# A change to a kernel

A Trainium2 kernel in Tile. Each change is traced through the code before it is run; then its result is given, and at the end why.

## The inputs

From the reference program:

~~~python
D_MODEL = 1024
BATCH = 1
SEQ = 256
DEPTH = 2
CHUNK = 64
SSD_HEAD_DIM = 64
SSD_WIDTH = D_MODEL // 2
SSD_HEADS = SSD_WIDTH // SSD_HEAD_DIM
SSD_GROUPS = 2
SSD_HPG = SSD_HEADS // SSD_GROUPS
SSD_STATE = 64
SSD_CONV = 4
SSD_XBC = SSD_WIDTH + 2 * SSD_GROUPS * SSD_STATE
RWKV_HEAD_DIM = 64
RWKV_WIDTH = D_MODEL // 4
RWKV_HEADS = RWKV_WIDTH // RWKV_HEAD_DIM
RWKV_DECAY_RANK = 32
RWKV_ICLR_RANK = 32
RWKV_GATE_RANK = 64
RWKV_SPLITS = [RWKV_WIDTH, RWKV_WIDTH, RWKV_WIDTH, RWKV_DECAY_RANK, RWKV_ICLR_RANK, RWKV_GATE_RANK]
RWKV_IN = sum(RWKV_SPLITS)
RWKV_GN_EPS = 64e-5
GLA_VALUE_DIM = 64
GLA_WIDTH = D_MODEL // 4
GLA_HEADS = GLA_WIDTH // GLA_VALUE_DIM
GLA_KEY_DIM = GLA_VALUE_DIM // 2
GLA_QK_WIDTH = GLA_HEADS * GLA_KEY_DIM
GLA_GATE_RANK = 16
GLA_GATE_TEMP = 16.0
MIX_WIDTH = SSD_WIDTH + RWKV_WIDTH + GLA_WIDTH
IN_SPLITS = [SSD_WIDTH, SSD_XBC, SSD_HEADS, RWKV_IN, GLA_QK_WIDTH, GLA_QK_WIDTH, GLA_WIDTH, GLA_WIDTH, GLA_GATE_RANK]
N_GROUPS = 4
~~~

The reference program's inputs, by name, type and shape:

~~~text
x: float32 [1, 256, 1024]
ln_in_g: float32 [1024]
ln_in_b: float32 [1024]
w_in: float32 [2, 1024, 2968]
ssd_conv_w: float32 [2, 4, 768]
ssd_conv_b: float32 [2, 768]
ssd_dt_bias: float32 [2, 8]
ssd_a_log: float32 [2, 8]
ssd_d: float32 [2, 8]
ssd_norm_g: float32 [2, 512]
rwkv_mu: float32 [2, 896]
rwkv_w0: float32 [2, 256]
rwkv_w2: float32 [2, 32, 256]
rwkv_a0: float32 [2, 256]
rwkv_a2: float32 [2, 32, 256]
rwkv_g2: float32 [2, 64, 256]
rwkv_k_k: float32 [2, 256]
rwkv_k_a: float32 [2, 256]
rwkv_r_k: float32 [2, 4, 64]
rwkv_ln_g: float32 [2, 256]
rwkv_ln_b: float32 [2, 256]
gla_w_a2: float32 [2, 16, 128]
gla_b_a: float32 [2, 128]
gla_norm_g: float32 [2, 256]
w_out: float32 [2, 1024, 1024]
ln1_g: float32 [2, 1024]
ln1_b: float32 [2, 1024]
moe_w_rg: float32 [2, 1024, 4]
moe_b_rg: float32 [2, 4]
moe_w_re: float32 [2, 1024, 32]
moe_b_re: float32 [2, 32]
moe_w_gate: float32 [2, 32, 1024, 512]
moe_w_up: float32 [2, 32, 1024, 512]
moe_w_down: float32 [2, 32, 512, 1024]
ln2_g: float32 [2, 1024]
ln2_b: float32 [2, 1024]
~~~

## The kernel

This version passes the check below. Parts that the changes do not touch are left out, as marked.

~~~python
import math
from contextlib import ExitStack, nullcontext
import concourse.bass as bass
import concourse.tile as tile
from concourse import mybir
from concourse.bass import ds
from concourse._compat import with_exitstack
F32 = mybir.dt.float32
F32R = mybir.dt.float32r
I32 = mybir.dt.int32
AF = mybir.ActivationFunctionType
OP = mybir.AluOpType
AX = mybir.AxisListType
L, T, D = 2, 256, 1024
N_IN = 2968
# ... lines 16 to 36 stand in the diff
            z1=(256, 256), gk=(2312, 128), gv=(2440, 256))
# ... lines 38 to 43 stand in the diff
SP = 2
FIRST = "lrq"
FT = "ddds"
Q2 = ("xxxx", "xxxx", "xxxx", "rrrr", "rrrr", "rrrr", "rrrr")
QT = ("rrrr",) * 4
# ... lines 49 to 52 left out
SUBV = 2
# ... lines 54 to 57 left out
for _n, _c in [("cw", 24), ("cb", 6), ("sng", 4), ("mu", 7), ("w0", 2), ("a0", 2), ("kk", 2),
               ("ka", 2), ("rk", 2), ("lng", 2), ("lnb", 2), ("ba", 1), ("gng", 2), ("D", 4),
               ("g1", 8), ("b1", 8), ("gx", 8), ("bx", 8)]:
# ... lines 61 to 76 left out
def hybrid_trunk(ctx, tc, x, w_in, w_sm, pp, sw, rows, w_r, lnv, cst, w_out,
                 w_gate, w_up, w_down, out, dbg=None, stages=None):
    nc = tc.nc
    const = ctx.enter_context(tc.tile_pool(name="const", bufs=1))
    ring = ctx.enter_context(tc.tile_pool(name="ring", bufs=NR))
    hring = ctx.enter_context(tc.tile_pool(name="hring", bufs=NH))
    wk = ctx.enter_context(tc.tile_pool(name="wk", bufs=1))
    sm = ctx.enter_context(tc.tile_pool(name="sm", bufs=SMB))
# ... lines 85 to 96 left out
    def ps(*shape, tag=None):
        t = tag or cur[0]
        t = "r" if t == "x" else t
        return shaped(psp.tile([128, 512], F32, tag="ps_" + t, name="ps", bufs=PB[t]), shape)
    def w512(*shape, name="w", tag=None):
        t = tag or cur[0]
        return shaped(wk.tile([128, 512], F32, tag="w_" + t, name=name, bufs=WB[t]), shape)
    def w256(*shape, name="w", tag=None):
        t = (tag or cur[0]) + "h"
        return shaped(wk.tile([128, 264], F32, tag="w_" + t, name=name, bufs=WB[t]), shape)
    def quarters(name, tag=None):
        return [[w512(512, name=name, tag=tag) for n in range(2)] for t in range(2)]
    def small(n, name, bufs=None, dt=F32):
        return sm.tile([128, n], dt, tag=name, name=name, bufs=bufs)
    mm = nc.tensor.matmul
# ... lines 112 to 117 left out
    def act(out, in_, func, **kw):
        i = nc.scalar.activation(out, in_, func, **kw)
        if func in tabs:
            chain_t(i)
        return i
    def tables(name):
        chain_t(nc.scalar.preload_act_table_set(name))
    def after(a, b):
        tc.add_manual_dep(a.ins, b.ins.name, mybir.DependencyInfo(mybir.DependencyClass.NoSync,
                                                                  mybir.DependencyReason.DATA), reason="order")
    V = nc.vector
    G = nc.gpsimd
    flat = lambda a: a.rearrange("p a b -> p (a b)")
# ... lines 131 to 144 left out
    ROWS = const.tile([128, L, 52], F32, name="ROWS")
    nc.sync.dma_start(out=C[:, 0:NC0], in_=cst[:, 0:NC0])
    nc.sync.dma_start(out=P, in_=pp.rearrange("l p n -> p l n"))
    def constants(l, i, k):
# ... lines 149 to 156 left out
        elif i == 2:
# ... lines 158 to 160 left out
            if l == 0:
                nc.sync.dma_start(out=ROWS, in_=bass.AP(tensor=rows.tensor, offset=rows.offset,
                                                        ap=[[0, 128], [52, L], [1, 52]]))
    def c(name, n=None, off=0):
        o = CC[name] + off
        return C[:, o:o + n]
    ident = c("ident", 128)
# ... lines 168 to 185 stand in the diff
                stats(h, t, n)
        stv = half.pop(t)[0]
# ... lines 188 to 194 stand in the diff
        mean, rstd, nm = norm_stats(h, t)
        V.scalar_tensor_tensor(nm, mean, -1.0, rstd, op0=OP.mult, op1=OP.mult)
        V.tensor_scalar(dst[t][0], h[t][0], mean, rstd, op0=OP.subtract, op1=OP.mult)
        act(dst[t][1], h[t][1], AF.Identity, scale=rstd, bias=nm)
    DP = const.tile([128, L, 25], F32, name="DP")
    def setup():
        for l in range(L):
            G.tensor_scalar(DP[:, l, 0:7], p_(l, "mu", 0, 7), -1.0, 1.0, op0=OP.mult, op1=OP.add)
            G.tensor_scalar(DP[:, l, 7:11], p_(l, "w0", 0, 4), 0.5, None, op0=OP.mult)
            G.tensor_scalar(DP[:, l, 11:13], p_(l, "ka", 0, 2), 0.5, None, op0=OP.mult)
            for o, n, k in ((15, "D", 4), (19, "sng", 4), (23, "gng", 2)):
                G.tensor_scalar(DP[:, l, o:o + k], p_(l, n, 0, k), 0.5, None, op0=OP.mult)
            G.tensor_scalar(DP[:, l, 13:15], p_(l, "ka", 0, 2), -0.5, 1.0, op0=OP.mult, op1=OP.add)
    last_x = [None, None]
    rows_gb = []
    def transposed(src, h, g, b, between):
        pt = [ps(2, 256, tag="rrrs"[kq]) for kq in range(4)]
# ... lines 212 to 216 left out
        o, hi, lo = ([w512(2, 256, name=n, tag=t) for kq in range(4)] for n, t in (("xT", "r"), ("xh", "x"), ("xl", "x")))
# ... lines 218 to 246 left out
    def bcast_rows():
# ... lines 248 to 253 left out
        for n in range(2):
            rows_gb.append([w512(512, name="lnv", tag="x") for i in range(2)])
            for i in range(2):
# ... lines 257 to 259 left out
                act(rows_gb[n][i], p, AF.Copy)
    def finish(h, rows):
        for t in range(2):
            mean, rstd, nm = norm_stats(h, t)
            for n in range(2):
                g, b = rows[n]
                o = w512(512, name="h")
                if t == 0 and n == 1:
                    V.scalar_tensor_tensor(nm, mean, -1.0, rstd, op0=OP.mult, op1=OP.mult)
                    act(o, h[t][n], AF.Identity, scale=rstd, bias=nm)
                    G.tensor_tensor(out=o, in0=o, in1=g, op=OP.mult)
                    G.tensor_tensor(out=o, in0=o, in1=b, op=OP.add)
                else:
# ... lines 273 to 280 stand in the diff
        n = w.shape[1:]
        hi = shaped(hring.tile([128, 1024], F32, tag="wh", name="whi"), n)
        i = act(hi.bitcast(F32R), w, AF.Copy)
        if last[0] is not None:
            after(i, last[0])
        last[0] = i
        nsub[0] += 1
        if eng is None:
            eng = G if nsub[0] % SUBV == 0 else V
        lo = shaped(hring.tile([128, 1024], F32, tag="wh", name="wlo"), n)
        eng.tensor_tensor(out=lo.bitcast(F32R), in0=w, in1=hi, op=OP.subtract)
        return hi.bitcast(F32R), lo.bitcast(F32R)
    def mm3(out, lhs, rhs, start, stop):
        mm(out, lhsT=lhs[0], rhs=rhs[0], start=start, stop=False)
        mm(out, lhsT=lhs[0], rhs=rhs[1], start=False, stop=False)
        mm(out, lhsT=lhs[1], rhs=rhs[0], start=False, stop=stop)
    def load_in(l, c0, n):
        v = slot()[:, 0:8 * n]
# ... lines 299 to 301 left out
    def blocks(l):
        r = []
        for ep in range(NE // 2):
            es = (2 * ep, 2 * ep + 1)
            r.append([w[l, e, i * 512:(i + 1) * 512, :] for w in (w_gate, w_up) for i in range(2) for e in es])
# ... lines 307 to 332 stand in the diff
        def __init__(self, l):
            self.w, self.wp, self.k = {}, {}, {}
# ... lines 335 to 342 stand in the diff
                nc.sync.dma_start(out=v, in_=w_out[l, i * 256:(i + 1) * 256, :].rearrange("(k p) c -> p k c", p=128))
                self.w[i] = v
            self.order = [(n, m) for n in self.w for m in range(1 if n == "gk" else 2)]
        def ahead(self, n, eng=None):
            while self.order and len(self.wp) < n:
                n_, m = self.order.pop(0)
                w = self.w[n_]
                self.wp[n_, m] = split(w[:, m] if isinstance(n_, int) else w[:, m * 4:(m + 1) * 4] if n_ == "gv"
                                       else w[:, :, m * 128:(m + 1) * 128], eng)
        def parts(self, nm, m):
            while (nm, m) not in self.wp:
                self.ahead(len(self.wp) + 1)
            r = self.wp.pop((nm, m))
            self.ahead(NA)
            return r
    def mixer(l, h, xT, gi, W):
# ... lines 359 to 364 left out
        at = {}
# ... lines 366 to 393 left out
        units = [(u, hs) for u in range(8) for hs in HS]
        def rwkv():
# ... lines 396 to 411 left out
            kk_ = w512(8, 64, name="kraw")
# ... lines 413 to 418 left out
            pw, pa, pg = ps(2, 256), ps(2, 256), ps(2, 256)
# ... lines 420 to 434 left out
            sq = w512(8, 64, name="sq")
# ... lines 436 to 442 left out
            ecw = w512(8, 64, name="ecw")
# ... lines 444 to 446 left out
            rn = w512(8, 64, name="rn")
# ... lines 448 to 456 left out
            AR = [w512(4, 2, 64, name="AR") for g in range(2)]
            bh = w512(8, 64, name="bh")
            V.tensor_tensor(out=bh, in0=kn, in1=ath.rearrange("p q (c t) -> p (q c) t", c=4), op=OP.mult)
            V.tensor_tensor(out=bh, in0=bh, in1=en, op=OP.mult)
            for g in range(2):
                us = slice(4 * g, 4 * g + 4)
# ... lines 463 to 466 left out
            aT = w512(8, 64, name="aT")
            Tm = w512(8, 64, name="Tm")
            TT = w512(8, 64, name="TT")
            X = w512(8, 64, name="X")
            rm0 = c("rmask", 64)[:, None, :].to_broadcast([128, 8, 64])
            lev = lambda s: W.k[1][:, None, 64 * s:64 * s + 64].to_broadcast([128, 8, 64])
            idb = id64[:, None, :].to_broadcast([128, 8, 64])
            lev1b = lev1T[:, None, :].to_broadcast([128, 8, 64])
            pb = ps(8, 64)
            for u, hs in units:
                mm(pb[hs, u, :], lhsT=AR[u // 4][hs, u % 4, 0, :], rhs=bh[hs, u, :])
            V.tensor_tensor(out=X, in0=pb, in1=lev(0), op=OP.mult)
            V.tensor_tensor(out=Tm, in0=X, in1=idb, op=OP.add)
            yield 1.6, 0
            pb = ps(8, 64)
            for u, hs in units:
                mm(pb[hs, u, :], lhsT=bh[hs, u, :], rhs=AR[u // 4][hs, u % 4, 0, :])
            V.tensor_tensor(out=aT, in0=pb, in1=rm0, op=OP.mult)
            V.tensor_tensor(out=TT, in0=aT, in1=lev1b, op=OP.mult)
            V.tensor_tensor(out=TT, in0=TT, in1=idb, op=OP.add)
            yield 1.6, 2
            kp = w512(8, 64, name="kp")
# ... lines 489 to 513 stand in the diff
                pb = ps(8, 64)
                for g in range(2):
                    V.tensor_tensor(out=AR[g][:, :, 1, :], in0=rr[:, 4 * g:4 * g + 4], in1=ecw[:, 4 * g:4 * g + 4],
                                    op=OP.mult)
# ... lines 518 to 548 stand in the diff
                                           op0=OP.mult, op1=OP.mult)
                pbn = ps(8, 64)
                mm(pbn, lhsT=blk, rhs=rkk)
                V.tensor_tensor(out=vv, in0=pbn, in1=vv, op=OP.mult)
                lg = w512(8, 64, name="lg")
                for q in range(2):
                    V.tensor_scalar(q2(lg)[:, q], gr[:, q], p_(l, "lng", q), None, op0=OP.mult)
                    V.scalar_tensor_tensor(gr[:, q], q2(vv)[:, q], p_(l, "lnb", q), gr[:, q], op0=OP.add, op1=OP.mult)
                sh["lg"], sh["bg"] = lg, gr
# ... lines 558 to 609 stand in the diff
                sn = small(128, "sn", bufs=2).rearrange("p (q t) -> p q t", q=2)
                for q in range(2):
                    u = q * 4 + cc
                    for hs in HS:
                        mm(p[hs, q, :], lhsT=M0[hs, u, :], rhs=S[cc][hs, q, :])
                    V.scalar_tensor_tensor(sn[:, q], S[cc][:, q], ecw[:, u, 63:64], N[:, u, :], op0=OP.mult, op1=OP.add)
# ... lines 616 to 642 stand in the diff
            yield 0.9, 2
            sh["o2"] = gr
        def small_proj():
            pd = ps(256)
            for k in (0, 4):
                for j in range(2):
                    for g in range(4):
                        mm(pd[32 * g:32 * g + 32], lhsT=W.k["wsm"][:, k + g], rhs=xT[k + g][j].bitcast(F32),
# ... lines 651 to 655 left out
        def conv(p, j0):
            a = w512(2, 256, name="cv")
            for m in range(2):
                w = lambda k: p_(l, "cw", (j0 + m) * 4 + k)
                act(a[:, m], p[:, m], AF.Identity, scale=w(3), bias=p_(l, "cb", j0 + m))
# ... lines 661 to 700 left out
        def prep():
            pt = ps(2, 8)
# ... lines 703 to 730 left out
            pc, pr = ps(2, 8), ps(256)
# ... lines 732 to 758 left out
            for hd in range(4):
                hs = slice(hd * 32, hd * 32 + 32)
# ... lines 761 to 769 left out
        def ssd():
# ... lines 771 to 796 left out
            for i in range(4):
# ... lines 798 to 811 left out
                if i % 2 == 0:
                    py = ps(2, 256)
# ... lines 814 to 822 left out
        def ssd_out(g):
# ... lines 824 to 832 left out
            rn = w256(256, name="rn")
# ... lines 834 to 840 left out
        def linear():
# ... lines 842 to 874 left out
            sq = w512(2, 256, name="sq")
# ... lines 876 to 878 left out
        def linear_out():
            yield from need("D", "sq")
            yg, sq = sh["yg"], sh["sq"]
            p = ps(2, 256)
            mm(flat(p), lhsT=blk, rhs=flat(sq))
            rn = w512(2, 256, name="rn")
# ... lines 885 to 893 left out
        def out_proj(a, n0):
# ... lines 895 to 900 left out
            hi, lo = w512(2, 256, name="yh"), w512(2, 256, name="yl")
# ... lines 902 to 943 left out
        while streams:
# ... lines 945 to 958 left out
            if d is None:
# ... lines 960 to 964 left out
            q[3] = clock[0] + LS * d[1]
        cur[0] = "x"
        return [h[0], F[1]]
    def moe(l, src, early, WR):
        pl = [ps(36, tag="r") for t in range(2)]
        h, zT = quarters("h"), [[], []]
        g1, b1 = p_(l, "g1", 0, 8), p_(l, "b1", 0, 8)
        def turn(t):
            pT = [ps(4, 128, tag="sr"[n]) for n in range(2)]
            for n in range(2):
# ... lines 975 to 988 stand in the diff
        normalize(src, h, 0)
        pT = turn(0)
        logits(0, 0, pT[0])
        normalize(src, h, 1)
        logits(0, 1, pT[1])
        pT = turn(1)
        for n in range(2):
            last_l = logits(1, n, pT[n])
# ... lines 997 to 1005 stand in the diff
                act(zh[t][n].bitcast(F32R), h[t][n], AF.Copy)
                G.tensor_tensor(out=zl[t][n].bitcast(F32R), in0=h[t][n], in1=zh[t][n], op=OP.subtract)
        zp = [[[a.bitcast(F32R) for a in r] for r in z] for z in (zh, zl)]
        def first_max(v, u, n, off, nm):
            run = small(u * n, nm + "r").rearrange("p (u n) -> p u n", u=u)
            V.tensor_tensor_scan(flat(run), c("big", u * n, off), flat(v), -3e38, op0=OP.min, op1=OP.max)
            yield
            top = small(u * (n + 1), nm + "t").rearrange("p (u n) -> p u n", u=u)
            G.memset(top[:, :, 0:1], 0.0)
            V.tensor_tensor(out=top[:, :, 1:n + 1], in0=run, in1=run[:, :, n - 1:n].to_broadcast([128, u, n]), op=OP.is_equal)
            yield
            oh = small(u * n, nm + "o").rearrange("p (u n) -> p u n", u=u)
            V.tensor_tensor(out=oh, in0=top[:, :, 1:n + 1], in1=top[:, :, 0:n], op=OP.subtract)
            return run[:, :, n - 1], oh
        def group():
            gm, og = yield from first_max(lgG, 2, 4, 64, "g")
            ge = small(8, "ge").rearrange("p (t n) -> p t n", t=2)
            V.tensor_tensor(out=ge, in0=lgG, in1=gm[:, :, None].to_broadcast([128, 2, 4]), op=OP.subtract)
# ... lines 1024 to 1033 left out
        def experts():
            m1, o1 = yield from first_max(lgE, 8, 8, 0, "e")
# ... lines 1036 to 1041 left out
        while any(r is None for r in res):
# ... lines 1043 to 1048 left out
        (og, gww), (m1, o1, m2, o2) = res
        ou = og.rearrange("p t g -> p (t g)")[:, :, None].to_broadcast([128, 8, 8])
        SE = small(64, "SE").rearrange("p (u e) -> p u e", e=8)
        V.tensor_tensor(out=SE, in0=o1, in1=o2, op=OP.add)
        V.tensor_tensor(out=SE, in0=SE, in1=ou, op=OP.mult)
# ... lines 1054 to 1058 left out
        RM = small(64, "RM").rearrange("p (t n) -> p t n", t=2)
        V.scalar_tensor_tensor(RM.rearrange("p t n -> p (t n)"), pr, 1.0, SE, op0=OP.add, op1=OP.mult)
        def gates():
            q = small(8, "qv")
            V.tensor_tensor(out=q, in0=m2, in1=m1, op=OP.subtract)
            act(q, q, AF.Exp)
            w1 = small(8, "w1")
            V.tensor_scalar(w1, q, 1.0, None, op0=OP.add)
# ... lines 1067 to 1073 stand in the diff
            pn = ps(32)
            mm(pn, lhsT=ones, rhs=SE[:, 0:32], start=True, stop=False)
            mm(pn, lhsT=ones, rhs=SE[:, 32:64], start=False, stop=True)
            cnt = small(1, "cnt")
            V.tensor_reduce(out=cnt, in_=pn, axis=AX.X, op=OP.max)
# ... lines 1079 to 1105 stand in the diff
            v = [load_rows(next(srcs), next(kinds)) for j in range(2)]
            b = [next(srcs).rearrange("(k p) c -> p k c", p=128) for j in range(2)]
            t = [[None] * 4 for j in range(2)]
            for q in (0, 2, 1, 3):
                for j in range(2):
# ... lines 1111 to 1123 stand in the diff
                p = ps(2, 256, tag="rs"[kq % 2])
                for i in range(2):
                    k = kq * 2 + i
                    for t in range(2):
                        for a in range(2):
                            mm(p[:, i, :], lhsT=zp[a][t][k // 4][:, (k % 4) * 128:(k % 4 + 1) * 128],
                               rhs=oh[:, t].rearrange("p a b -> p (a b)"), start=(t + a == 0), stop=(t + a == 2))
                a = w512(2, 256, name="xg", tag="d")
                for i in range(2):
                    k = kq * 2 + i
                    if kq % 2:
                        act(a[:, i], p[:, i], AF.Identity, scale=g1[:, k:k + 1], bias=b1[:, k:k + 1])
                    else:
                        V.tensor_scalar(a[:, i], p[:, i], g1[:, k:k + 1], b1[:, k:k + 1], op0=OP.mult, op1=OP.add)
                xg.append(a)
        def up(ep, Wg, Wu):
# ... lines 1140 to 1160 left out
            pt = ps(4, 128)
# ... lines 1162 to 1166 left out
        def down(ep, Wd, hT, gT, gs):
            last = ep == NE // 2 - 1
            py = [None, None]
# ... lines 1170 to 1188 left out
        held = None
        for ep in range(NE // 2):
# ... lines 1191 to 1200 left out
            if ep == 0:
                GA, cnti = gates()
# ... lines 1203 to 1210 left out
    def overflow(l, zp, hs, RM, GA, cnti):
        v = nc.values_load(cnti[0:1, 0:1], min_val=0, max_val=T)
        with tc.If(v > CAP):
# ... lines 1214 to 1219 left out
            with tc.For_i(0, NE, 1) as e:
                for base in (64, 128, 192):
                    nb = 64
                    oh = w512(2, nb, name="soh", tag="d")
# ... lines 1224 to 1227 left out
                        V.tensor_scalar(oh[:, t], c("iota", 64), rs_[:, t:t + 1], None, op0=OP.is_equal)
# ... lines 1229 to 1240 left out
                    xg = w512(8, nb, name="sxg", tag="d")
                    for k in range(8):
                        V.tensor_scalar(xg[:, k], p[:, k], p_(l, "g1", k), p_(l, "b1", k), op0=OP.mult, op1=OP.add)
# ... lines 1244 to 1254 left out
                    pt = ps(4, nb)
# ... lines 1256 to 1259 left out
                    for n in range(2):
                        py = ps(512)
# ... lines 1262 to 1273 left out
                for a in (rov, gov):
                    tmp = small(62, "stmp").rearrange("p (t n) -> p t n", t=2)
                    V.tensor_copy(out=tmp, in_=a[:, :, 1:32])
                    V.tensor_copy(out=a[:, :, 0:31], in_=tmp)
            for t in range(2):
                stats(hs, t, 0)
    src, h, gi, W = xin, xin, 0, Weights(0)
    def between():
        if l > 0:
            W.ahead(WE, V)
    for l in range(L):
        xT = transposed(src, h, p_(l, "gx", 0, 8), p_(l, "bx", 0, 8), between)
        if l == 0:
            setup()
        last[0] = last_x[LX]
        F = mixer(l, h, xT, gi, W)
        if stages == "mixer":
# ... lines 1291 to 1297 stand in the diff
            W = Weights(l + 1)
            src, h, gi = acc, quarters("h"), 4 + 4 * l
    if stages is None:
        finish(acc, rows_gb)
# ... lines 1302 to 1359 left out
_ORDER = ["x", "w_in", "w_sm", "pp", "sw", "rows", "w_r", "lnv", "cst", "w_out", "w_gate", "w_up", "w_down"]
def kernel(**inputs):
# ... lines 1362 to 1367 left out
    args = [nc.dram_tensor(f"in_{n}_dram", arrays[n].shape, _mybir.dt.from_np(arrays[n].dtype),
                           kind="ExternalInput").ap() for n in _ORDER]
# ... lines 1370 to 1374 left out
~~~

## The check

Each version is built for the chip and then run in the instruction-level simulator with its race detector on. The run must end, and the outputs must be finite and agree with the reference within bounds. A version can fail by a data race, a semaphore race, a deadlock, NaN or inf, wrong values, a read of memory that it has not written, or a refusal by the build. The simulator fills memory that was never written with NaN and refuses most reads of bytes that still belong to an earlier tile. Tile gives a tile its slot at its first write; tiles of one tag take their slots in the order in which the code first writes them, while other ready work may be reordered; a deadlock over slots is found when the kernel is built.

## Change 1, to the kernel above

~~~diff
--- before.py
+++ after.py
@@ -16,21 +16,20 @@
 NE, FF = 32, 512
 CAP = 64
 NR = 5
-NM = 0
-AT = 3
 NH = 10
 PB = dict(r=3, d=3, s=2)
 WB = dict(x=13, r=27, d=9, s=7, sh=4)
 PRI = ("r", "side", "s", "g", "d")
-LS = 1.5
+LS = 2.0
 GO = 0
 CAP_R = 2.5
 KW = 1.0
 DL = 2.0
 NA = 3
 GR = 2
-PRE = ("xxxx", "xxxx", "rrrr", "rrrr", "rrrr")
-QUADS = ("rrrd", "ddds", "dsss", "xxxx", "xxxx", "rrrr", "rrrr", "rrrr")
+KINDS = ("xxxx", "xxxx", "rrrr", "rrrr", "rrrr", "R", "R", "R", "R", "R", "H", "H", "H", "H", "H",
+         "rrrd", "ddds", "dsss", "xxxx", "xxxx", "rrrr", "rrrr", "rrrr")
+ISSUE = ((5, 6, 0, 1, 7, 2, 3, 4, 8, 15, 9, 10, 11, 12, 13, 14, 16), (18, 20, 19, 21, 22))
 ZT = "r"
 ZZ = "r"
 COLS = dict(r=(1288, 256), v=(1800, 256), bc=(1024, 256), x0=(512, 256), x1=(768, 256), gg=(2696, 256), z0=(0, 256),
@@ -38,6 +37,7 @@
 ORDER = ("r", "v", "bc", "x0", "x1", "gk", "gv", "gg", "z0", "z1")
 OUTS = (0, 1, 2, 3)
 RA = (0, 0, 1, 1)
+RB_ = (0, 0, 0, 0)
 XG = (0, 1, 2)
 LX = 1
 WE = 1
@@ -168,18 +168,21 @@
     ones = c("ones", 128)
     strict = c("strict", 128)
     blk = c("blk", 128)
+    cen = c("cen", 128)
     eps_kk, eps_gn, eps_rms, eps_ln, one_c, mhalf = (c("eps", 1, i) for i in range(6))
     HS = [slice(0, 64), slice(64, 128)]
     def p_(l, name, i=0, n=1):
         o = PP[name] + i
         return P[:, l, o:o + n]
     SEL = const.tile([64, 8], F32, name="SEL")
-    half = {}
+    half, scaled = {}, [None]
     def stats(h, t, n):
         if t not in half:
             half[t] = small(2 * 6, "bst%d" % t).rearrange("p (c s) -> p c s", c=2), set()
         half[t][1].add(n)
-        V.bn_stats(out=half[t][0][:, n, :], in_=h[t][n])
+        i = V.bn_stats(out=half[t][0][:, n, :], in_=h[t][n])
+        if t and scaled[0] is not None:
+            after(i, scaled[0])
     def norm_stats(h, t):
         for n in range(2):
             if t not in half or n not in half[t][1]:
@@ -188,7 +191,8 @@
         mv = small(2, "bmv%d" % t)
         rs = small(3, "brs%d" % t)
         V.bn_aggr(out=mv, in_=flat(stv))
-        V.tensor_scalar(rs[:, 0:1], mv[:, 1:2], 1e-5, None, op0=OP.add)
+        i = V.tensor_scalar(rs[:, 0:1], mv[:, 1:2], 1e-5, None, op0=OP.add)
+        scaled[0] = None if t else i
         G.tensor_tensor(out=rs[:, 1:2], in0=rs[:, 0:1], in1=mhalf, op=OP.pow)
         return mv[:, 0:1], rs[:, 1:2], rs[:, 2:3]
     def normalize(h, dst, t):
@@ -273,8 +277,8 @@
                     V.scalar_tensor_tensor(o, h[t][n], mean, g, op0=OP.subtract, op1=OP.mult)
                     V.scalar_tensor_tensor(o, o, rstd, b, op0=OP.mult, op1=OP.add)
                 nc.sync.dma_start(out=out[0, t * 128:(t + 1) * 128, n * 512:(n + 1) * 512], in_=o)
-    def slot(tag="w", bufs=NR):
-        return ring.tile([128, 2048], F32, tag=tag, name="wslot", bufs=bufs)
+    def slot():
+        return ring.tile([128, 2048], F32, tag="w", name="wslot")
     nsub = [0]
     last = [None]
     def split(w, eng=None):
@@ -307,26 +311,33 @@
             r.append([w_down[l, e, i * 256:(i + 1) * 256, :] for i in range(2) for e in es])
         r[-3], r[-2] = r[-2], r[-3]
         return [b for g in r for b in g]
+    order = [None]
+    def fetch(out, in_):
+        i = nc.sync.dma_start(out=out, in_=in_)
+        if order[0]:
+            if order[0] is not True:
+                after(i, order[0])
+            order[0] = i
     def load_rows(src, kind):
         k, n = src.shape[0] // 128, src.shape[1]
         src = src.rearrange("(k p) c -> p k c", p=128)
-        if kind in "RM":
-            v = (slot() if kind == "R" else slot("wm", NM)).rearrange("p (k c) -> p k c", k=k)
-            nc.sync.dma_start(out=v, in_=src)
+        if kind == "R":
+            v = slot().rearrange("p (k c) -> p k c", k=k)
+            fetch(v, src)
             v = v.rearrange("p k c -> p (k c)")
             return [v[:, j * 512:(j + 1) * 512] for j in range(4)]
         if kind == "H":
             r = []
             for i in range(2):
                 v = hring.tile([128, 1024], F32, tag="wh", name="whalf")
-                nc.sync.dma_start(out=v.rearrange("p (k c) -> p k c", k=k // 2), in_=src[:, i * k // 2:(i + 1) * k // 2])
+                fetch(v.rearrange("p (k c) -> p k c", k=k // 2), src[:, i * k // 2:(i + 1) * k // 2])
                 r += [v[:, 0:512], v[:, 512:1024]]
             return r
         r = []
         for j in range(4):
             v = w512(512, name="wq", tag=kind[j])
             a, b = divmod(j * 512, n)
-            nc.sync.dma_start(out=v, in_=src[:, a, b:b + 512])
+            fetch(v, src[:, a, b:b + 512])
             r.append(v)
         return r
     class Weights:
@@ -335,8 +346,6 @@
             for i, (n, o, k) in enumerate([("lrq", 2056, 256), ("k", 1544, 256)] + [(n, *COLS[n]) for n in ORDER]):
                 v, k = load_in(l, o, k)
                 self.w[n] = v.rearrange("p (k c) -> p k c", k=8)
-                if i == AT - 1:
-                    self.early = [load_rows(b, "M") for b in blocks(l)[:NM]]
                 constants(l, i, self.k)
             for i in OUTS:
                 v = slot().rearrange("p (k c) -> p k c", k=2)
@@ -489,25 +498,19 @@
             V.tensor_tensor(out=kp, in0=kk_, in1=f.rearrange("p q (c t) -> p (q c) t", c=4), op=OP.mult)
             kh = w512(8, 64, name="kh")
             V.tensor_tensor(out=kh, in0=kp, in1=en, op=OP.mult)
-            BR = [w512(4, 2, 64, name="BR") for g in range(2)]
-            KR = [w512(4, 2, 64, name="KR") for g in range(2)]
-            rmask = c("rmask", 128)[:, None, :].to_broadcast([128, 4, 128])
-            rm1 = c("rmask", 64, 64)[:, None, :].to_broadcast([128, 4, 64])
-            def tok(src, dst, eng):
+            RB = [[w512(4, 2, 64, name="RB") for g in range(2)] for j in range(2)]
+            PV = [w512(8, 64, name="PV") for j in range(2)]
+            KR = w512(8, 64, name="KR")
+            AZ = [w512(4, 2, 64, name="AZ") for g in range(2)]
+            bc4 = lambda a, hs: a[hs][:, None, :].to_broadcast([64, 4, 64])
+            rm1 = c("rmask", 64, 64)
+            eend = ecw[:, :, 63:64].to_broadcast([128, 8, 64])
+            def side():
                 p = ps(8, 64)
                 for u, hs in units:
-                    mm(p[hs, u, :], lhsT=src(u)[hs], rhs=ident[hs, hs])
+                    mm(p[hs, u, :], lhsT=AR[u // 4][hs, u % 4, 0, :], rhs=ident[hs, hs])
                 for g in range(2):
-                    if eng:
-                        act(dst(g), p[:, 4 * g:4 * g + 4], AF.Copy)
-                    else:
-                        V.tensor_copy(out=dst(g), in_=p[:, 4 * g:4 * g + 4])
-            AZ = [w512(4, 2, 64, name="AZ") for g in range(2)]
-            Kt = w512(8, 64, name="Kt")
-            Vt = w512(8, 64, name="Vt")
-            eend = ecw[:, :, 63:64].to_broadcast([128, 8, 64])
-            def side():
-                tok(lambda u: AR[u // 4][:, u % 4, 0, :], lambda g: AZ[g][:, :, 0, :], 1)
+                    act(AZ[g][:, :, 0, :], p[:, 4 * g:4 * g + 4], AF.Copy)
                 yield 1.6, 0
                 yield from need("rr")
                 rr = sh["rr"]
@@ -518,31 +521,48 @@
                 for u, hs in units:
                     mm(pb[hs, u, :], lhsT=bh[hs, u, :], rhs=AR[u // 4][hs, u % 4, 1, :])
                 for g in range(2):
-                    V.tensor_tensor(out=BR[g][:, :, 1, :], in0=pb[:, 4 * g:4 * g + 4], in1=rm1, op=OP.mult)
+                    for j, hs in enumerate(HS):
+                        V.tensor_tensor(out=RB[j][g][hs, :, 1, :], in0=pb[hs, 4 * g:4 * g + 4], in1=bc4(rm1, hs), op=OP.mult)
                 G.tensor_tensor(out=bh, in0=bh, in1=eend, op=OP.mult)
                 yield 1.6, 1
                 for g in range(2):
-                    pk = ps(4, 128)
+                    us = slice(4 * g, 4 * g + 4)
+                    pk = ps(4, 2, 64)
                     for i in range(4):
-                        for hs in HS:
-                            mm(pk[hs, i, :], lhsT=kh[hs, g * 4 + i, :], rhs=flat(AR[g][hs, i]))
-                    V.tensor_tensor(out=KR[g].rearrange("p a b c -> p a (b c)"), in0=pk, in1=rmask, op=OP.mult)
+                        for j, hs in enumerate(HS):
+                            mm(flat(pk[HS[1 - j], i]), lhsT=kh[hs, g * 4 + i, :], rhs=flat(AR[g][hs, i]))
+                    V.tensor_tensor(out=KR[:, us], in0=pk[:, :, 0, :], in1=rm0[:, us], op=OP.mult)
+                    for j, hs in enumerate(HS):
+                        ht = HS[1 - j]
+                        V.tensor_tensor(out=RB[j][g][ht, :, 1, :], in0=pk[ht, :, 1, :], in1=bc4(rm1, ht), op=OP.mult)
                 G.tensor_tensor(out=kh, in0=kh, in1=eend, op=OP.mult)
                 yield 4, 1.5
-                tok(lambda u: bh[:, u, :], lambda g: BR[g][:, :, 0, :], 1)
-                yield 1.6, 0
                 yield from need("vv")
                 vv = sh["vv"]
-                tok(lambda u: vv[:, u, :], lambda g: Vt[:, 4 * g:4 * g + 4], 1)
+                p = ps(8, 64)
+                for u in range(8):
+                    for j, hs in enumerate(HS):
+                        mm(p[HS[1 - j], u, :], lhsT=vv[hs, u, :], rhs=cen[hs, hs])
+                for j in range(2):
+                    act(PV[j][HS[1 - j]], p[HS[1 - j]], AF.Copy)
                 yield 1.6, 1.2
                 p = ps(8, 64)
-                for u, hs in units:
-                    mm(p[hs, u, :], lhsT=KR[u // 4][hs, u % 4, 0, :], rhs=Vt[hs, u, :])
+                for u in range(8):
+                    for j, hs in enumerate(HS):
+                        ht = HS[1 - j]
+                        mm(p[hs, u, :], lhsT=KR[ht, u, :], rhs=PV[j][ht, u, :])
                 for g in range(2):
                     act(AZ[g][:, :, 1, :], p[:, 4 * g:4 * g + 4], AF.Copy)
                 yield 1.6, 1
-                tok(lambda u: kh[:, u, :], lambda g: Kt[:, 4 * g:4 * g + 4], 1)
-                yield 1.6, 1
+                for g in range(2):
+                    pt = [ps(4, 64) for j in range(2)]
+                    for i in range(4):
+                        for a, b in ((bh, 0), (kh, 1)):
+                            for j, hs in enumerate(HS):
+                                mm(pt[j][HS[(j + b) % 2], i, :], lhsT=a[hs, g * 4 + i, :], rhs=ident[hs, hs])
+                    for j in range(2):
+                        act(RB[j][g][:, :, 0, :], pt[j], AF.Copy)
+                    yield 1.6, 1
                 rkk = w512(8, 64, name="rkk")
                 for q in range(2):
                     V.scalar_tensor_tensor(q2(rkk)[:, q], q2(rr)[:, q], p_(l, "rk", q), q2(kp)[:, q],
@@ -558,52 +578,70 @@
                 yield 0.9, 2
                 sh["side"] = True
             streams.append(["side", "r", side(), clock[0]])
-            for s in range(1, 6):
+            for s in range(1, 5):
                 X = w512(8, 64, name="X")
                 p = ps(8, 64)
                 for u, hs in units:
                     mm(p[hs, u, :], lhsT=aT[hs, u, :], rhs=Tm[hs, u, :])
                 V.tensor_tensor(out=X, in0=p, in1=lev(s), op=OP.mult)
                 yield 1.6, 1
-                if s < 5:
-                    p1 = ps(8, 64)
-                    for u, hs in units:
-                        mm(p1[hs, u, :], lhsT=TT[hs, u, :], rhs=X[hs, u, :])
-                    V.tensor_tensor(out=Tm, in0=p1, in1=Tm, op=OP.add)
-                    yield 1.6, 0
+                p1 = ps(8, 64)
+                for u, hs in units:
+                    mm(p1[hs, u, :], lhsT=TT[hs, u, :], rhs=X[hs, u, :])
+                V.tensor_tensor(out=Tm, in0=p1, in1=Tm, op=OP.add)
+                yield 1.6, 0
                 p2 = ps(8, 64)
                 for u, hs in units:
                     mm(p2[hs, u, :], lhsT=X[hs, u, :], rhs=TT[hs, u, :])
                 V.tensor_tensor(out=TT, in0=p2, in1=TT, op=OP.add)
                 yield 1.6, 1
+            lo, hi = ([slice(b, b + 32) for b in o] for o in ((0, 64), (32, 96)))
+            X = w512(8, 64, name="X")
+            p = ps(8, 64)
+            for u in range(8):
+                for j in range(2):
+                    mm(p[hi[j], u, 0:32], lhsT=aT[lo[j], u, 32:64], rhs=Tm[lo[j], u, 0:32])
+            for j in range(2):
+                V.tensor_copy(out=X[hi[j], :, 0:32], in_=p[hi[j], :, 0:32])
+            yield 0.8, 1
+            p = ps(8, 64)
+            for u in range(8):
+                for j in range(2):
+                    mm(p[lo[j], u, 0:32], lhsT=X[hi[j], u, 0:32], rhs=TT[hi[j], u, 32:64])
+            for j in range(2):
+                V.tensor_copy(out=TT[lo[j], :, 32:64], in_=p[lo[j], :, 0:32])
+            yield 0.8, 1
             yield from need("side")
-            PQ = [w512(4, 2, 64, name="PQ") for g in range(2)]
+            PQ = w512(8, 64, name="PQ")
             for g in range(2):
-                p = ps(4, 128)
+                us = slice(4 * g, 4 * g + 4)
+                p = ps(4, 2, 64)
                 for i in range(4):
                     for hs in HS:
-                        mm(p[hs, i, :], lhsT=TT[hs, g * 4 + i, :], rhs=flat(AZ[g][hs, i]))
-                act(PQ[g].rearrange("p a b c -> p a (b c)"), p, AF.Copy)
+                        mm(flat(p[hs, i]), lhsT=TT[hs, g * 4 + i, :], rhs=flat(AZ[g][hs, i]))
+                copy = V.tensor_copy if g == 0 else lambda out, in_: act(out, in_, AF.Copy)
+                copy(out=PQ[:, us], in_=p[:, :, 0, :])
+                for j, hs in enumerate(HS):
+                    copy(out=PV[j][hs, us], in_=p[hs, :, 1, :])
             yield 2.3, 0.8
             GT = w512(8, 64, name="GT")
             M0 = w512(8, 64, name="M0")
             for g in range(2):
                 p = ps(4, 2, 64)
                 for i in range(4):
-                    for hs in HS:
-                        mm(flat(p[hs, i]), lhsT=PQ[g][hs, i, 0, :], rhs=flat(BR[g][hs, i]))
+                    for j, hs in enumerate(HS):
+                        mm(flat(p[hs, i]), lhsT=PQ[hs, g * 4 + i, :], rhs=flat(RB[j][g][hs, i]))
                 us = slice(4 * g, 4 * g + 4)
                 V.tensor_tensor(out=GT[:, us], in0=p[:, :, 1, :], in1=AR[g][:, :, 1, :], op=OP.add)
                 act(M0[:, us], p[:, :, 0, :], AF.Copy)
             yield 2.3, 0
             p = ps(8, 64)
-            for u, hs in units:
-                g, i = u // 4, u % 4
-                mm(p[hs, u, :], lhsT=BR[g][hs, i, 0, :], rhs=PQ[g][hs, i, 1, :], start=True, stop=False)
-                mm(p[hs, u, :], lhsT=Kt[hs, u, :], rhs=Vt[hs, u, :], start=False, stop=True)
+            for u in range(8):
+                for j, hs in enumerate(HS):
+                    mm(p[hs, u, :], lhsT=RB[j][u // 4][:, u % 4, 0, :], rhs=PV[j][:, u, :])
             N = w512(8, 64, name="N")
             act(N, p, AF.Copy)
-            yield 3.2, 1
+            yield 1.6, 1
             S = [None, N.rearrange("p (q c) t -> p q c t", q=2)[:, :, 0, :]]
             for cc in (1, 2):
                 p = ps(2, 64)
@@ -616,27 +654,24 @@
                 V.tensor_tensor(out=sn, in0=p, in1=sn, op=OP.add)
                 S.append(sn)
                 yield 0.5, 1
-            p = ps(8, 64)
-            for u, hs in units:
+            py = ps(8, 64)
+            for u in range(8):
                 g, cc = u // 4, u % 4
-                mm(p[hs, u, :], lhsT=PQ[g][hs, cc, 1, :], rhs=BR[g][hs, cc, 1, :], start=True, stop=False)
-                mm(p[hs, u, :], lhsT=Vt[hs, u, :], rhs=KR[g][hs, cc, 1, :], start=False, stop=(cc == 0))
-                if cc:
-                    mm(p[hs, u, :], lhsT=S[cc][hs, g, :], rhs=GT[hs, u, :], start=False, stop=True)
-            y = w512(8, 64, name="y")
-            act(y, p, AF.Copy)
-            yield 4.5, 0.8
-            pc = ps(8, 64)
-            mm(pc, lhsT=c("cen", 128), rhs=y)
+                for j, hs in enumerate(HS):
+                    mm(py[hs, u, :], lhsT=PV[j][:, u, :], rhs=RB[j][g][:, cc, 1, :], start=True, stop=(cc == 0))
+                for j, hs in enumerate(HS):
+                    if cc:
+                        mm(py[hs, u, :], lhsT=S[cc][hs, g, :], rhs=GT[hs, u, :], start=False, stop=True)
             sq = w512(8, 64, name="sq")
-            act(sq, pc, AF.Square)
-            yield 0.9, 0.8
+            act(sq, py, AF.Square)
+            yield 2.8, 0.8
             p = ps(8, 64)
             mm(p, lhsT=blk, rhs=sq)
             rn = w512(8, 64, name="rn")
             act(rn, p, AF.Ln, scale=1.0 / 64, bias=eps_gn)
             act(rn, rn, AF.Exp, scale=-0.5)
-            V.tensor_tensor(out=y, in0=pc, in1=rn, op=OP.mult)
+            y = w512(8, 64, name="y")
+            V.tensor_tensor(out=y, in0=py, in1=rn, op=OP.mult)
             V.tensor_tensor(out=y, in0=y, in1=sh["lg"], op=OP.mult)
             V.tensor_tensor(out=gr, in0=q2(y), in1=sh["bg"], op=OP.add)
             dump("yr", gr)
@@ -975,14 +1010,25 @@
                 for k in range(4):
                     nc.tensor.transpose(pT[n][:, k], h[t][n][:, k * 128:(k + 1) * 128], ident)
             return pT
+        pw = ps(36, tag="r")
+        for k in range(8):
+            mm(pw, lhsT=b1[:, k:k + 1].to_broadcast([128, 128]), rhs=WR[:, k, :], start=(k == 0), stop=(k == 7))
+        lb = small(36, "lb")
+        V.tensor_tensor(out=lb, in0=pw, in1=ROWS[:, l, 16:52], op=OP.add)
+        V.tensor_tensor(out=WR, in0=WR, in1=g1[:, :, None].to_broadcast([128, 8, 36]), op=OP.mult)
+        aid = c("aid", 128)
+        ag = [w512(4, 128, name="ag", tag="s") for n in range(2)]
+        for n in range(2):
+            G.tensor_tensor(out=ag[n], in0=aid[:, None, :].to_broadcast([128, 4, 128]),
+                            in1=g1[:, 4 * n:4 * n + 4, None].to_broadcast([128, 4, 128]), op=OP.mult)
+        acc = [[ps(512, tag="s" if t * n else "d") for n in range(2)] for t in range(2)]
         def logits(t, n, p):
             a = w512(4, 128, name="zT", tag=ZT)
+            if n:
+                V.tensor_copy(out=a, in_=p)
+            else:
+                act(a, p, AF.Copy)
             for k in range(4):
-                g, b = g1[:, 4 * n + k:4 * n + k + 1], b1[:, 4 * n + k:4 * n + k + 1]
-                if n:
-                    V.tensor_scalar(a[:, k], p[:, k], g, b, op0=OP.mult, op1=OP.add)
-                else:
-                    act(a[:, k], p[:, k], AF.Identity, scale=g, bias=b)
                 i = mm(pl[t], lhsT=a[:, k], rhs=WR[:, 4 * n + k, :], start=(n + k == 0), stop=(n * k == 3))
             zT[t].append(a)
             return i
@@ -997,9 +1043,9 @@
         lgG = small(8, "lgG").rearrange("p (t g) -> p t g", t=2)
         lgE = small(64, "lgE").rearrange("p (u e) -> p u e", e=8)
         for t in range(2):
-            V.tensor_tensor(out=lgG[:, t], in0=pl[t][:, 0:4], in1=ROWS[:, l, 16:20], op=OP.add)
+            V.tensor_tensor(out=lgG[:, t], in0=pl[t][:, 0:4], in1=lb[:, 0:4], op=OP.add)
             V.tensor_tensor(out=lgE[:, 4 * t:4 * t + 4].rearrange("p u e -> p (u e)"), in0=pl[t][:, 4:36],
-                            in1=ROWS[:, l, 20:52], op=OP.add)
+                            in1=lb[:, 4:36], op=OP.add)
         zh, zl = quarters("z", ZZ), quarters("z", ZZ)
         for t in range(2):
             for n in range(2):
@@ -1067,7 +1113,8 @@
             V.reciprocal(out=w1, in_=w1)
             V.tensor_tensor(out=w1, in0=w1, in1=gww.rearrange("p t g -> p (t g)"), op=OP.mult)
             V.tensor_tensor(out=q, in0=w1, in1=q, op=OP.mult)
-            V.tensor_tensor(out=o1, in0=o1, in1=w1[:, :, None].to_broadcast([128, 8, 8]), op=OP.mult)
+            i = V.tensor_tensor(out=o1, in0=o1, in1=w1[:, :, None].to_broadcast([128, 8, 8]), op=OP.mult)
+            after(i, oh_)
             V.tensor_tensor(out=o2, in0=o2, in1=q[:, :, None].to_broadcast([128, 8, 8]), op=OP.mult)
             GA = small(64, "GA").rearrange("p (u e) -> p u e", e=8)
             V.tensor_tensor(out=GA, in0=o1, in1=o2, op=OP.add)
@@ -1079,27 +1126,38 @@
             cnti = small(1, "cnti", dt=I32)
             V.tensor_copy(out=cnti, in_=cnt)
             return GA.rearrange("p (t g) e -> p t (g e)", t=2), cnti
-        acc = [[ps(512, tag="s" if t * n else "d") for n in range(2)] for t in range(2)]
         iota = c("iota", 64)[:, None, :].to_broadcast([128, 4, 64])
         srcs = iter(blocks(l)[len(early):])
         nb = 6 * NE - len(early)
-        kinds = ["R"] * NR + ["H"] * (NH // 2) + list(QUADS)
+        kinds = []
         rest = ["H"] * (NH // 2) + list(Q2)
         tail = ((["H"] * (NH // 2) + list(QT)) * 2)[:TAIL - 2] if l + 1 < L else []
         nb -= 2
         while len(kinds) < nb - len(tail):
-            kinds += ["M"] * NM + ["R"] * NR + rest
+            kinds += ["R"] * NR + rest
         kinds = iter(kinds[:nb - len(tail)] + tail)
         for t in range(2):
             for n in range(2):
                 for k in range(4):
-                    i = mm(acc[t][n][:, k * 128:(k + 1) * 128], lhsT=zT[t][n][:, k], rhs=c("aid", 128), start=(k == 0), stop=False)
+                    kk_ = 4 * n + k
+                    i = mm(acc[t][n][:, k * 128:(k + 1) * 128], lhsT=b1[:, kk_:kk_ + 1].to_broadcast([128, 128]), rhs=aid,
+                           start=(k == 0), stop=False)
+                    if RB_[2 * t + n]:
+                        after(i, last_l)
+                for k in range(4):
+                    i = mm(acc[t][n][:, k * 128:(k + 1) * 128], lhsT=zT[t][n][:, k], rhs=ag[n][:, k], start=False, stop=False)
                     if RA[2 * t + n]:
                         after(i, last_l)
+        for i in ISSUE[1]:
+            early[i] = load_rows(*early[i])
+        order[0] = None
+        def take():
+            b = early.pop(0) if early else (next(srcs), next(kinds))
+            return load_rows(*b) if type(b) is tuple else b
         def load(n):
             r = []
             for w in range(n):
-                v = [early.pop(0) if early else load_rows(next(srcs), next(kinds)) for i in range(4)]
+                v = [take() for i in range(4)]
                 r.append([[v[j], v[2 + j]] for j in range(2)])
             return r
         def load_last():
@@ -1111,13 +1169,13 @@
                     t[j][q] = w512(512, name="wq", tag="r")
                     nc.sync.dma_start(out=t[j][q], in_=b[j][:, q // 2, q % 2 * 512:q % 2 * 512 + 512])
             return [[v[j], t[j]] for j in range(2)]
-        xg, ohf, GA, cnti = [], None, None, None
+        xg, ohf, GA, cnti, oh_ = [], None, None, None, None
         def gather(ep):
-            nonlocal xg, ohf
+            nonlocal xg, ohf, oh_
             ohf = w512(2, 4, 64, name="oh", tag="d")
             oh = ohf.bitcast(F32R)
             for t in range(2):
-                V.tensor_tensor(out=oh[:, t], in0=iota,
+                oh_ = V.tensor_tensor(out=oh[:, t], in0=iota,
                                 in1=RM[:, t, 2 * ep:2 * ep + 4, None].to_broadcast([128, 4, 64]), op=OP.is_equal)
             xg = []
             for kq in range(4):
@@ -1291,7 +1349,9 @@
             break
         WR = w512(8, 36, name="WR", tag="x")
         nc.sync.dma_start(out=WR, in_=w_r[l].rearrange("(k p) c -> p k c", p=128))
-        early = W.early + [load_rows(b, k) for b, k in zip(blocks(l)[NM:], PRE)]
+        early, order[0] = list(zip(blocks(l), KINDS)), True
+        for i in ISSUE[0]:
+            early[i] = load_rows(*early[i])
         acc, zp, RM, GA, cnti = moe(l, F, early, WR)
         overflow(l, zp, acc, RM, GA, cnti)
         if l + 1 < L:
~~~

### Trace

1. Hunks in order.
 - Constants: NM, AT, PRE and QUADS leave; LS is 2.0; KINDS (23 entries), ISSUE and RB_ arrive.
 - `cen` alias. `scaled` gives ordering edges between Vector instructions of the statistics.
 - `slot()` keeps only tag "w". `fetch` chains weight DMAs on sync; `W.early` leaves.
 - rwkv/side: BR, KR pair, Kt, Vt become RB (4 tiles), PV (2), one KR; PSUM halves are crossed.
 - Level 5 of the inverse becomes two 32-row products; PQ shrinks to one tile; N and py use K=128; centering moves into V.
 - moe: pw, lb, WR scaled by g1, ag, bias matmuls into acc, acc created sooner.
 - gates: `after(i, oh_)`; early list holds tuples; `take()`.

2. Crossed halves, j=0. `mm(flat(pk[HS[1 - j], i]), lhsT=kh[hs...], rhs=flat(AR[g][hs, i]))` takes rows 0-63 and writes partitions 64-127; j=1 does the reverse. Could two row tiles meet in one bank × quadrant? Quadrants 2-3 get only row tile 0, quadrants 0-1 only row tile 64. The Trainium skill's PSUM page says different quadrants of one bank may be accessed together. The row position follows the operands and the column position the output, so each position is legal.

3. The `pt` pair puts both kinds of product in one tile, so it needs separate care. For bh (b=0) row tile j writes pt[j] at HS[j]; for kh (b=1) row tile j writes pt[j] at HS[1-j]. Bank pt[j] sees row tile j alone. All 128 partitions and all 4 columns blocks are written before `act(RB[j][g][:, :, 0, :], pt[j], AF.Copy)`. Both tiles can be held with PB r=3, and nothing they need waits on a further r bank.

4. Who fills RB, PV and KR? RB[j][g] slot 1: partitions HS[j] from pb, partitions HS[1-j] from pk; slot 0 from pt. PV[j]: HS[1-j] from the `cen` product, HS[j] from `copy(out=PV[j][hs, us]...)` for g=0 and 1, covering u 0-7. KR is whole after g=0,1, and KR[ht] holds head j. The product `lhsT=KR[ht, u, :], rhs=PV[j][ht, u, :]` pairs head j with head j's V and lands at hs. Every read finds written bytes. The rwkv stream reads them after `need("side")`.

5. Algebra of the centering. Before, y was a sum linear in V, then `cen` acted over the value dimension. Now V is multiplied by cen[hs, hs] as it is turned; Q, N, S and y are all linear in V on that axis, M0 and GT do not contain it. So py equals the old pc, assuming cen is block diagonal per 64, which its earlier use before a per-head `blk` mean implies (its data are left out). `vv` itself is uncentered for the `pbn` bonus, and `V.tensor_tensor(out=vv...)` comes later than the PE read.

6. K=128 sums. N for u, j: RB[j] slot 0 has bh^T at HS[j], kh^T at HS[1-j]; PV[j] has Q at HS[j] and V at HS[1-j]. That is the old two-term sum in one matmul. M0 and GT use `RB[j][g][hs, i]`, the bh and b parts only, matching the old BR.

7. py accumulation, u=1 (cc=1): j=0 with start on quadrants 0-1, j=1 with start on quadrants 2-3, then the two S products without start. Does the second start wipe the first group's bits? The Trainium skill's PSUM page makes the zero region bank × written quadrants, so it clears only 2-3. At u=2 start clears bits of finished columns. For u=0 and 4 nothing accumulates and S[0]=None is skipped. The old code never put j=1's start between; the quadrant rule still separates them.

8. Level 5. lo = 0-31, 64-95; hi = 32-63, 96-127. p[hi] = aT[lo,32:64]^T · Tm[lo,0:32] = A21·T11. Then p[lo] = X[hi]^T · TT[hi,32:64] = (T22·A21·T11)^T, placed in TT[lo, :, 32:64]. After levels 0-4 blocks have size 32 and that corner is zero, so a copy equals the old add. The mask lev(5) would only pick this block; its values are left out. Only X[hi, :, 0:32] is written and only that is read. Starts 0/32/64/96 with K=32 are legal, one row tile per quadrant.

9. Pool slots of tag r in rwkv: RB 4, PV 2, KR 1, AZ 2 = 9 against the old 8; PQ is 1 against 2. Is there a slot cycle? At `lg` the visible live set is AR 2, bh, kh, kp, ecw, rr, vv, gr, aT, Tm, TT, X up to 2, the 9, rkk and lg: about 25, assuming the hidden ones use r. WB r is 27. xT's four slots may be waited for, and its readers do not depend on these tiles. Other lifetimes are left out, so some risk remains.

10. moe PSUM: first writes on r are pw, pT(0)[1], pl[0], pT(1)[1], pl[1]. pw dies after lb; three slots suffice. acc is first written where it was.

11. moe algebra: logits = zT·(g1·WR) + b1·WR + rows. pw reads raw WR before `V.tensor_tensor(out=WR, in0=WR...)`, an ordering Tile tracks. acc: bias product plus zT·ag with ag = aid·g1. First k=0 has start=True; k=1..3 find clear bits and overwrite; the second loop adds on set bits. `b1[...].to_broadcast([128, 128])` as stationary operand is a zero free step, [128,128] fp32; the partition dimension still steps a row.

12. Early list: ISSUE[0] has 17 entries (all of 0-16), ISSUE[1] 18,20,19,21,22; 17 stays a tuple and `take()` loads it. srcs skips 23; nb-2 = 167, where before 185 less 18 = 167, the same kinds sequence.

13. Slots there: r: blocks 2,3,4 and 15 give 12+3 = 15, zT 4, z 8: exactly 27. Block 20 takes zT's four; 21 and 22 wait for blocks 2-4. Those are released by the first expert pair, whose blocks 0-11 are all issued earlier on sync. x: 18 takes slots of h or F; 19 may wait for block 0, equally free to go. d: 15 and 16 take 4, oh 1, xg 4 = 9 = WB d; 17 waits for their release. The ring has 5 R, hring 10 halves, each exact. No DMA ahead of blocks 0-16 waits on them.

14. Edges: `after` always names an earlier instruction on the same engine. `scaled` is reset at t=1. `after(i, oh_)` needs a gather before `gates()`; lines 1191-1200 are left out, so that cannot be closed.

15. Weighing: no wrong operand, unwritten read or bank conflict was found. The riskiest new access is the py group with interleaved starts, closed by the per-quadrant zero region with `mm(py[hs, u, :], lhsT=S[cc]...)`. Remaining risk is a slot deadlock in tags r or d through hidden lines, then oh_ being None. The forecast is a pass.

Verdict before the run: it passes the check (chance of passing: 80 in 100).

### Result

The version passed the check.

## Why change 1 passed

A near version deadlocked:

~~~text
DeadlockException: Deadlock detected!
Tile gt_7816 (needed by I-7817, InstMemset from kernel.py::1045) is waiting for a slot of tag 'gt' (without tag= or offset=, a tile's tag is its name) of pool 'sm' (bufs=1); all of that tag's slots are held by gt_2324.
Tile et_7819 (needed by I-7820, InstMemset from kernel.py::1045) is waiting for a slot of tag 'et' (without tag= or offset=, a tile's tag is its name) of pool 'sm' (bufs=1); all of that tag's slots are held by et_2327.
Tile ft_7836 (needed by I-7837, InstMemset from kernel.py::1045) is waiting for a slot of tag 'ft' (without tag= or offset=, a tile's tag is its name) of pool 'sm' (bufs=1); all of that tag's slots are held by ft_2344.
[cut]
~~~

From that version to this one (the hunks that bear on the fault; 8 others are left out):

~~~diff
--- before.py
+++ after.py
@@ -30,5 +30,5 @@
 KINDS = ("xxxx", "xxxx", "rrrr", "rrrr", "rrrr", "R", "R", "R", "R", "R", "H", "H", "H", "H", "H",
          "rrrd", "ddds", "dsss", "xxxx", "xxxx", "rrrr", "rrrr", "rrrr")
-ISSUE = (5, 6, 0, 1, 7, 2, 3, 4, 8, 15, 9, 10, 11, 12, 13, 14, 16, 18, 20, 19, 21, 22, 17)
+ISSUE = ((5, 6, 0, 1, 7, 2, 3, 4, 8, 15, 9, 10, 11, 12, 13, 14, 16), (18, 20, 19, 21, 22))
 ZT = "r"
 ZZ = "r"
@@ -1125,11 +1140,23 @@
             for n in range(2):
                 for k in range(4):
-                    i = mm(acc[t][n][:, k * 128:(k + 1) * 128], lhsT=zT[t][n][:, k], rhs=c("aid", 128), start=(k == 0), stop=False)
+                    kk_ = 4 * n + k
+                    i = mm(acc[t][n][:, k * 128:(k + 1) * 128], lhsT=b1[:, kk_:kk_ + 1].to_broadcast([128, 128]), rhs=aid,
+                           start=(k == 0), stop=False)
+                    if RB_[2 * t + n]:
+                        after(i, last_l)
+                for k in range(4):
+                    i = mm(acc[t][n][:, k * 128:(k + 1) * 128], lhsT=zT[t][n][:, k], rhs=ag[n][:, k], start=False, stop=False)
                     if RA[2 * t + n]:
                         after(i, last_l)
+        for i in ISSUE[1]:
+            early[i] = load_rows(*early[i])
+        order[0] = None
+        def take():
+            b = early.pop(0) if early else (next(srcs), next(kinds))
+            return load_rows(*b) if type(b) is tuple else b
         def load(n):
             r = []
             for w in range(n):
-                v = [early.pop(0) if early else load_rows(next(srcs), next(kinds)) for i in range(4)]
+                v = [take() for i in range(4)]
                 r.append([[v[j], v[2 + j]] for j in range(2)])
             return r
@@ -1323,8 +1350,7 @@
         WR = w512(8, 36, name="WR", tag="x")
         nc.sync.dma_start(out=WR, in_=w_r[l].rearrange("(k p) c -> p k c", p=128))
-        early, order[0] = [None] * len(KINDS), True
-        for i in ISSUE:
-            early[i] = load_rows(blocks(l)[i], KINDS[i])
-        order[0] = None
+        early, order[0] = list(zip(blocks(l), KINDS)), True
+        for i in ISSUE[0]:
+            early[i] = load_rows(*early[i])
         acc, zp, RM, GA, cnti = moe(l, F, early, WR)
         overflow(l, zp, acc, RM, GA, cnti)
~~~

The easiest place to break is slot order. The early weights must leave room for tiles the experts need first, because tiles of one tag are first written in code order, as the check states.

In the passing version `ISSUE[0]` loads only blocks 0 to 16 before `moe`. Tag x then holds WR 1, blocks 0 and 1 (8) and `h` 4, which is 13 of 13. Tag r holds blocks 2 to 4 and 15 (15), zT 4 and z 8, which is 27 of 27. Tag d holds 4, plus `oh` 1 and `xg` 4, which is 9 of 9. `for i in ISSUE[1]` stands after the zT and z writes, and block 17 stays a tuple for `take()`.

The near version loaded all 23 blocks before `moe`:
- Tag x needed 1+16=17 of 13 ahead of `h`.
- Tag r was filled by 27 weight tiles ahead of zT.
- The weights are released only by expert matmuls, and those need `h` and zT.

The message prints only the `gt`, `et` and `ft` memsets, held by earlier tiles of the same names. Likely these are the second layer's routing tiles waiting on the first layer's, whose readers never got logits. The printed part does not name the x or r pair.

The trace in hindsight. The forecast was right. Step 13 decided it: it summed r to 27 and d to 9 and placed the second issue list behind zT and z. It gave no x total, where the near version is worst, at 17 against 13.

Steps 9, 13 and 14 rested partly on left-out lines: other r lifetimes, whether F sits in tag x, and whether a gather precedes `gates()`. The pass settles for the build that `oh_` is set in time and that no slot cycle remains. It also settles for the simulator that the interleaved starts in py give right values; on the chip that rests on the Trainium skill's per-quadrant zero region.

To carry over. When weight prefetch is moved ahead of other first writes of the same tags, add up each tag's slots in code order, counting every tile that must be written before the prefetched ones can be released.
